# A change to a kernel

A Trainium2 kernel in Tile. Each change is traced through the code before it is run; then its result is given, and at the end why.

## The inputs

From the reference program:

~~~python
D_MODEL = 2048
BATCH = 1
SEQ = 512
DEPTH = 1
HEAD_DIM = 128
N_HEADS_SB = 8
N_HEADS_DSA = 8
N_IDX_HEADS = 16
IDX_DIM = 64
TOPK_MAX = 256
D_FF = 5632
CONV_WIDTH = 3
N_BUCKETS = 32
MAX_DISTANCE = 128
Q_BLOCK = 128
EPS = 1e-6
W_SB = N_HEADS_SB * HEAD_DIM
W_DSA = N_HEADS_DSA * HEAD_DIM
IN_SIZES = (W_SB, W_SB, W_SB, W_DSA, W_DSA, W_DSA,
            N_IDX_HEADS * IDX_DIM, IDX_DIM, N_IDX_HEADS, D_MODEL, D_MODEL)
P_IN = 3 * W_SB + 3 * W_DSA + N_IDX_HEADS * IDX_DIM + IDX_DIM + N_IDX_HEADS + 2 * D_MODEL
kernel_name = 'hybrid_stickbreak_dsa_convffn_block'
_drawn_inputs = setup_inputs
def setup_inputs(seed: int = 0) -> dict:
    key = jax.random.key(seed)
    ks = jax.random.split(key, 20)
    f32 = jnp.float32
    def nrm(k, shape, fan_in):
        return jax.random.normal(k, shape, f32) * fan_in ** -0.5
    return {
        'x': jax.random.normal(ks[0], (BATCH, SEQ, D_MODEL), f32),
        'c': jax.random.normal(ks[1], (BATCH, D_MODEL), f32),
        'w_ada': 0.5 * nrm(ks[2], (DEPTH, D_MODEL, 6 * D_MODEL), D_MODEL),
        'b_ada': 0.01 * jax.random.normal(ks[3], (DEPTH, 6 * D_MODEL), f32),
        'g_mix': 1.0 + 0.05 * jax.random.normal(ks[4], (DEPTH, D_MODEL), f32),
        'w_in': nrm(ks[5], (DEPTH, D_MODEL, P_IN), D_MODEL),
        'w_o_sb': nrm(ks[6], (DEPTH, W_SB, D_MODEL), W_SB),
        'w_o_dsa': nrm(ks[7], (DEPTH, W_DSA, D_MODEL), W_DSA),
        'w_out': nrm(ks[8], (DEPTH, D_MODEL, D_MODEL), D_MODEL),
        'rel_bias': 0.5 * jax.random.normal(ks[9], (N_BUCKETS, N_HEADS_DSA), f32),
        'g_ffn': 1.0 + 0.05 * jax.random.normal(ks[10], (DEPTH, D_MODEL), f32),
        'w_gate': nrm(ks[11], (DEPTH, D_MODEL, D_FF), D_MODEL),
        'w_up': nrm(ks[12], (DEPTH, D_MODEL, D_FF), D_MODEL),
        'conv_w': nrm(ks[13], (DEPTH, CONV_WIDTH, D_FF), CONV_WIDTH),
        'conv_b': 0.01 * jax.random.normal(ks[14], (DEPTH, D_FF), f32),
        'w_down': nrm(ks[15], (DEPTH, D_FF, D_MODEL), D_FF),
        'g_final': 1.0 + 0.05 * jax.random.normal(ks[16], (D_MODEL,), f32),
    }
def setup_inputs(seed=0):
    import zlib
    import numpy as np
    out = dict(_drawn_inputs(seed))
    spreads = {}
    factors = {'b_ada': 5.336, 'g_mix': 5.743, 'rel_bias': 4.001, 'g_ffn': 3.661, 'conv_b': 25.533}
    for name, (base, spread) in spreads.items():
        noise = np.random.default_rng([zlib.crc32(name.encode()), seed]).standard_normal(out[name].shape)
        drawn = base * np.exp(spread * noise) if base else spread * noise
        out[name] = __import__('jax').numpy.asarray(drawn.astype(out[name].dtype))
    for name, factor in factors.items():
        out[name] = (out[name] * factor).astype(out[name].dtype)
    return out
~~~

## The kernel

This version passes the check below. Parts that the changes do not touch are left out, as marked.

~~~python
import math
from contextlib import ExitStack
import numpy as np
import concourse.bass as bass
import concourse.tile as tile
from concourse import mybir
from concourse._compat import with_exitstack
from concourse.masks import make_identity
F32 = mybir.dt.float32
F32R = mybir.dt.float32r
AF = mybir.ActivationFunctionType
OP = mybir.AluOpType
S = 512
D = 2048
KT = D // 128
TT = S // 128
HD = 128
NH = 8
NIX = 16
DIX = 64
NSEL = 128
DFF = 5632
FT = DFF // 128
NB = 32
EPS = 1e-6
C_QSB, C_KSB, C_VSB = 0, 1024, 2048
C_QDS, C_KDS, C_VDS = 3072, 4096, 5120
C_QIX, C_KIX, C_GSB, C_GDS = 6144, 7168, 7248, 9296
SH1, SC1, GT1, SH2, SC2, GT2 = range(6)
FILL = -3.3e38
CAUSAL = -3.0e38
NEG = -1.0e30
TAB = 640
NSLOT = 63
AHEAD = 20
LEAD = 10
AHEAD = 10
SP0 = 22
GR = (1,2,2,2,2,2,2,2,1)
PLAIN = 4
DELAY = 3
IXY = 8
R0 = 1
R1 = 8
RT = 4
PD = 6
TKS = 0
TKN = 2
C0 = 2
RM = 1
ROOM = 3
ROOM2 = 5
DSF = 8
OP1 = 0
PW = 0
MPE = 'vvv'
MPF = 'vvv'
MPN = 3
DSK = 4
OSE = 'pppp'
MSE = 'vvvv'
PM = 'pppppv'
R1N = 4
HF = 1
SUP = 'vppp'
SUP1 = 'pppp'
SCE = 'vp'
# ... lines 68 to 80 stand in the diff
PK = 10
SC0 = 4
LS = 8
L0 = 1
BY_DMA = 14
def bucket_table():
    d = 511 - np.arange(TAB)
    n = np.maximum(d, 0)
    half = NB // 2
    nf = np.maximum(n, 1).astype(np.float32)
    big = half + (np.log(nf / np.float32(half)) / np.float32(math.log(128 / half)) * np.float32(NB - half)).astype(np.int32)
    b = np.where(n < half, n, np.minimum(big, NB - 1))
    return (np.arange(NB)[:, None] == b[None, :]).astype(np.float32)
@with_exitstack
def block_kernel(ctx, tc, x, c, w_ada, b_ada, g_mix, w_in, w_o_sb, w_o_dsa, w_out, rel_bias,
                 g_ffn, w_gate, w_up, conv_w, conv_b, w_down, g_final, buckets, out, dbg=None):
    nc = tc.nc
    x, w_ada, w_in, w_o_sb, w_o_dsa, w_out = x[0], w_ada[0], w_in[0], w_o_sb[0], w_o_dsa[0], w_out[0]
    w_gate, w_up, conv_w, w_down, out = w_gate[0], w_up[0], conv_w[0], w_down[0], out[0]
    def pool(name, bufs, space=None):
        kw = {} if space is None else {"space": space}
        return ctx.enter_context(tc.tile_pool(name=name, bufs=bufs, **kw))
    const = pool("const", 1)
    small = pool("small", 8)
    slots = pool("slots", NSLOT)
    wraw = pool("wraw", 4)
    wsp = pool("wsp", 3)
    psum = pool("psum", 8, bass.MemoryType.PSUM)
    dram = pool("dram", 1, bass.MemoryType.DRAM)
    ctx.enter_context(tc.manual_schedule())
    def T(dt=F32):
        return slots.tile([128, 512], dt, tag="slot", name="slot")
    def ps():
        return psum.tile([128, 512], F32, tag="ps", name="ps")
    def dump(name, ap):
        if dbg is not None:
            dbg(name, ap)
    steps = []
    units, raws, added_, summed_, parts, at = [], [], [], [], [], [0]
    def U(w, k0, nk, c0, nn, fn, early=False):
        steps.append(((w, k0, nk, c0, nn, early), fn))
        units.append(steps[-1][0])
    def US(w, k0, c0, fn, by_dma=False):
        steps.append(((w, k0, 4, c0, 256, "seven by dma" if by_dma else "seven"), fn))
        units.append(steps[-1][0])
    def UR(w, k0, c0, fn):
        steps.append(((w, k0, 2, c0, 512, "seven by dma"), fn))
        units.append(steps[-1][0])
    def F(fn):
        steps.append((None, fn))
    front, back, side, rate = [], [], [], [1, 1]
    credit = [0]
    def advance(q, n=1):
        while q and n > 0:
            try:
                next(q[0])
                n -= 1
            except StopIteration:
                q.pop(0)
    def drain(q):
        while q:
            advance(q)
    def seven_blocks(r, spec):
        w, k0, nk, c0, nn, kind = spec
# ... lines 145 to 148 left out
    def low_parts():
        while lows:
# ... lines 151 to 153 left out
    def load(spec):
        w, k0, nk, c0, nn, kind = spec
        raw = wraw.tile([128, 1792], F32, tag="raw", name="raw")
        if is_seven(spec):
            b, wb = seven_blocks(raw, spec)
# ... lines 159 to 162 left out
            return raw
        r = raw[:, 0:nk * nn]
        cols = c0 if isinstance(c0, tuple) else (c0,)
        m = nn // len(cols)
        for i, c in enumerate(cols):
# ... lines 168 to 170 left out
    def loaded_sums(r, spec):
        if spec[5] == "seven by dma":
            b, wb = seven_blocks(r, spec)
            for u in range(2):
                nc.gpsimd.dma_start(b[:, :, 2 + u], wb[:, :, u, 1 - u], accum_op=OP.add)
    def sums_of(r, spec):
        if not is_seven(spec):
            return
        b, _ = seven_blocks(r, spec)
# ... lines 180 to 183 left out
    def convert(r, spec):
        nn, kind = spec[4], spec[5]
        h = wsp.tile([128, 1792], F32R, tag="wh", name="wh")
        l = wsp.tile([128, 1792], F32R, tag="wl", name="wl")
        if is_seven(spec):
            nc.scalar.copy(h, r)
            nc.vector.tensor_sub(l, r, h.bitcast(F32))
            return tuple(v.rearrange("p (q b c) -> p q b c", q=spec[2] // 2, b=7) for v in (h, l))
        h, l = h[:, 0:r.shape[1]], l[:, 0:r.shape[1]]
        nc.scalar.copy(h, r)
# ... lines 194 to 198 left out
    def ahead():
        def loads(n):
            while len(raws) < min(n, len(units)):
                raws.append(load(units[len(raws)]))
        def sums(n):
            while len(summed_) < min(n, len(units)):
# ... lines 205 to 207 left out
        while len(parts) < min(at[0] + 3, len(units)):
            n = len(parts)
            loads(n + 4)
            while len(added_) < min(n + 3, len(units)):
                loaded_sums(raws[len(added_)], units[len(added_)])
                added_.append(True)
            sums(n + 2)
            parts.append(convert(raws[n], units[n]))
            raws[n] = None
    def run():
        for spec, fn in steps:
            if spec is None:
# ... lines 220 to 230 left out
    xn = [[T() for _ in range(4)] for _ in range(TT)]
# ... lines 232 to 237 left out
    for g in range(4):
        for t in range(TT):
# ... lines 240 to 245 left out
    def first_load(n):
        while len(first_raw) < min(n, len(first_cols)):
            k0, k1, k, nk = first_cols[len(first_raw)]
            raw = T().rearrange("p (k v n) -> p k v n", k=nk, v=2)
            for i in range(nk):
                nc.sync.dma_start(raw[:, i], wav2[:, k + i, SH1:SC1 + 1, 128 * k0:128 * k1])
            first_raw.append(raw)
# ... lines 253 to 283 left out
    def mm3(o, sh, sl, mh, ml, start, stop, skip=False):
        nc.tensor.matmul(o, lhsT=sh, rhs=mh, start=start, stop=False, skip_group_check=skip)
        nc.tensor.matmul(o, lhsT=sh, rhs=ml, start=False, stop=False, skip_group_check=skip)
        nc.tensor.matmul(o, lhsT=sl, rhs=mh, start=False, stop=stop, skip_group_check=skip)
    def proj_t(w, c0, nt, acts, done, k0=0, k1=KT, width=128, early=False, before=None):
        st = {}
        def go(h, l, kk, nk):
            if kk == k0:
                st["b"] = [ps() for _ in range(nt)]
            for k in range(kk, kk + nk):
                ah, al = acts[k]
                for n in range(nt):
                    c = slice(n * width, (n + 1) * width)
                    mm3(st["b"][n][0:width, :], h[:, k - kk, c], l[:, k - kk, c], ah, al, k == k0, k == k1 - 1)
            if kk + nk == k1:
                done(st["b"])
        for kk in range(k0, k1, 4):
            nk = min(4, k1 - kk)
            if before is not None:
                F(lambda kk=kk: before(kk))
            U(w, kk, nk, c0, nt * width, lambda h, l, kk=kk, nk=nk: go(h, l, kk, nk), early)
    def proj_n(w, c0, acts, done):
        st = {}
        def go(h, l, kk):
            if kk == 0:
                st["b"] = [ps() for _ in range(2)]
            for k in range(kk, kk + 4):
                ah, al = acts[k]
                for t in range(TT):
                    s = slice(128 * t, 128 * (t + 1))
                    o = st["b"][t // 2][:, 256 * (t % 2):256 * (t % 2) + 256]
                    mm3(o, ah[:, s], al[:, s], h[:, k - kk, :], l[:, k - kk, :], k == 0 and t % 2 == 0, k == KT - 1 and t % 2 == 1, True)
# ... lines 316 to 320 left out
    PRODUCTS["R"] = tuple((b, a) for a, b in PRODUCTS["L"])
    ROOMS = {"L": (6, 0, 5, 2, 3, 1, 4), "R": (6, 0, 5, 1, 3, 2, 4)}
    def room_of(banks, i):
        return banks[i // 2][:, 256 * (i % 2):256 * (i % 2) + 256]
    def right_sums(f0, f1, engines="ppvv"):
        t12, t34 = T(), T()
        a, b = slice(0, 256), slice(256, 512)
        e1, e3, e2, e4 = (nc.gpsimd if e == "p" else nc.vector for e in engines)
        e1.tensor_sub(t12[:, a], f1[:, b], f1[:, a])
        e3.tensor_sub(t34[:, a], f0[:, b], f1[:, b])
        e2.tensor_sub(t12[:, b], t12[:, a], f0[:, b])
        e4.tensor_add(t34[:, b], f0[:, a], t12[:, b])
        return t12, t34
    def right_parts(f0, f1, t12, t34, put, engines="vvv"):
        a, b = slice(0, 256), slice(256, 512)
        one = T(F32R)
        nc.scalar.copy(one[:, a], f1[:, a])
        nc.vector.tensor_sub(one[:, b], f1[:, a], one[:, a].bitcast(F32))
        res = [(one[:, a], one[:, b])]
        for t, e in zip((f0, t12, t34), engines):
            h, l = T(F32R), T(F32R)
            nc.scalar.copy(h, t)
# ... lines 343 to 345 left out
    def right_factors(f0, f1, put):
        right_parts(f0, f1, *right_sums(f0, f1), put)
    def seven_products(banks, left, right, first, last, form="L"):
        of_bank = [r // 2 for r in ROOMS[form]]
        for i, (a, b) in enumerate(PRODUCTS[form]):
            mm3(room_of(banks, ROOMS[form][i]), *left(a), *right[b], first and of_bank[i] not in of_bank[:i],
                last and of_bank[i] not in of_bank[i + 1:], True)
    def plain_products(banks, h, l, act, last):
        ah, al = act
        for i, u, t in ((0, 0, 0), (5, 0, 1), (2, 1, 0), (7, 1, 1)):
            c, s = slice(128 * u, 128 * u + 128), slice(256 * t, 256 * t + 256)
            mm3(room_of(banks, i), h[:, c], l[:, c], ah[:, s], al[:, s], False, last, True)
    def combine(banks, each=None, mixed=False):
        c0, c1, w = T(), T(), T()
        a, b = slice(0, 256), slice(256, 512)
        def two(x):
# ... lines 362 to 364 left out
        nc.scalar.copy(w[:, a], banks[3][:, a])
        nc.vector.tensor_add(two(c0), two(banks[0]), twice(w[:, a]))
        nc.vector.tensor_add(w[:, b], banks[2][:, a], c0[:, b])
        nc.vector.tensor_sub(c0[:, b], c0[:, b], banks[1][:, b])
        nc.vector.tensor_add(c0[:, b], banks[2][:, b], c0[:, b])
        if each is not None:
            each(0, c0)
        nc.vector.tensor_sub(two(c1), two(banks[1]), twice(w[:, b]))
        if mixed:
            nc.vector.tensor_add(c1[:, b], banks[3][:, b], c1[:, b])
        if each is not None:
            each(1, c1)
        return c0, c1
    def leave(banks):
        res = [T() for _ in range(4)]
        for i in (3, 0, 2, 1):
            n = 256 if i == 3 else 512
            nc.scalar.copy(res[i][:, 0:n], banks[i][:, 0:n])
        return res
    def combine_right(y0, y1, v, w):
        a, b = slice(0, 256), slice(256, 512)
# ... lines 386 to 392 left out
    def proj_seven(ws, factors, before=None, k1=KT, plain=None, k2=None, by_dma=False):
        st = [None] * len(ws)
        k2 = k1 if k2 is None else k2
        def go(h, l, i, k0):
            if k0 == 0:
                st[i] = [ps() for _ in range(4)]
# ... lines 399 to 408 left out
        for k0 in range(0, k1, 4):
            if before is not None:
                F(lambda k0=k0: before(k0))
            for i, (w, c0, _) in enumerate(ws):
# ... lines 413 to 416 left out
    def split(src, scale=1.0):
        h, l = T(F32R), T(F32R)
        nc.scalar.activation(h, src, AF.Copy, scale=scale)
        if scale == 1.0:
            nc.vector.tensor_sub(l, src, h.bitcast(F32))
        else:
            nc.vector.scalar_tensor_tensor(l, src, scale, h.bitcast(F32), op0=OP.mult, op1=OP.subtract)
        return h, l
# ... lines 425 to 428 left out
    def adas():
        todo = [(v, 512 * g, k) for v in (GT1, SC2, SH2, GT2) for g in range(4) for k in range(KT)]
        raw, ends = [], []
        def get(n):
            while len(raw) < min(n, len(todo)):
                v, c0, k = todo[len(raw)]
                raw.append(T())
                nc.sync.dma_start(raw[-1], wav[:, k, v * D + c0:v * D + c0 + 512])
        get(PD)
        for n, (v, c0, k) in enumerate(todo):
            s = c_act[:, k:k + 1]
            if k == 0:
                acc = T()
                nc.vector.tensor_scalar(acc, raw[n], s, None, op0=OP.mult)
            else:
                nc.vector.scalar_tensor_tensor(acc, raw[n], s, acc, op0=OP.mult, op1=OP.add)
            raw[n] = None
            if k == KT - 1:
                ends.append(gate2_rows(c0, acc) if v == GT2 else ada_end(v, c0, acc))
            if k % 2 == 1:
                get(n + 1 + PD)
# ... lines 450 to 452 left out
        for _ in range(2):
            advance(ends)
            yield
    def gate2_rows(c0, acc):
        ah, al = split(acc)
# ... lines 458 to 464 left out
        gt2_d.append(dram.tile([128, 512], F32, name=f"gt2_{len(gt2_d)}"))
# ... lines 466 to 476 left out
    def rstd_of(ssq, n):
        m = small.tile([128, n], F32, tag="rs", name="rs_m")
        nc.vector.tensor_scalar(m, ssq, 1.0 / D, EPS, op0=OP.mult, op1=OP.add)
# ... lines 480 to 486 left out
        nc.vector.tensor_scalar(u, u, -0.5, 1.5, op0=OP.mult, op1=OP.add)
# ... lines 488 to 490 left out
    def spread(r, both=False):
        pb = ps()
        for t in range(TT):
# ... lines 494 to 501 left out
    def modulate(tiles, rb, put):
        us = {}
        def first(i):
            src, s, _ = tiles[i]
# ... lines 506 to 508 left out
        for i, (_, _, sh) in enumerate(tiles):
# ... lines 510 to 517 left out
            else:
                nc.vector.scalar_tensor_tensor(l, u, sh, h.bitcast(F32), op0=OP.add, op1=OP.subtract)
# ... lines 520 to 523 left out
    def first_norm():
        nc.scalar.preload_act_table_set("sqrt_and_others")
        ssq = const.tile([128, TT, 4], F32, name="ssq")
        for g in range(4):
            for t in range(TT):
                junk = T()
                nc.scalar.activation(junk, xn[t][g], AF.Square, accum_out=ssq[:, t, g:g + 1])
            if g == 3:
                ss1 = const.tile([128, TT], F32, name="ss1")
                nc.vector.tensor_reduce(out=ss1, in_=ssq, op=OP.add, axis=mybir.AxisListType.X)
                r1 = rstd_of(ss1, TT)
            for d in range(4 * g, 4 * g + 4):
                pt = ps()
                for t in range(TT):
# ... lines 538 to 541 left out
                else:
                    nc.scalar.copy(xT[d], pt)
# ... lines 544 to 556 left out
    def first_ada():
        for n, (k0, k1, k, nk) in enumerate(first_cols):
# ... lines 559 to 562 left out
            for i in range(nk):
# ... lines 564 to 568 left out
                elif acc is None:
                    acc = T()[:, 0:256 * w].rearrange("p (v n) -> p v n", v=2)
                    nc.vector.tensor_scalar(acc, a, c, None, op0=OP.mult)
                else:
                    nc.vector.scalar_tensor_tensor(acc, a, c, acc, op0=OP.mult, op1=OP.add)
# ... lines 574 to 579 left out
    def hidden(k0, k1):
        while not fin:
            advance(back)
        p, acc, first = fin.pop(0)
        while late:
# ... lines 585 to 589 left out
        nc.vector.scalar_tensor_tensor(smix[:, k0:k1], modv[:, SC1 * KT + k0:SC1 * KT + k1], 1.0,
                                       vecs[:, 96 + k0:96 + k1], op0=OP.add, op1=OP.mult)
        for d in range(k0, k1):
# ... lines 593 to 595 left out
            if d == 0:
                y = T()
                nc.vector.tensor_scalar(y, u, s, b, op0=OP.mult, op1=OP.add)
# ... lines 599 to 605 left out
    def hidden_rest_():
        while rest:
# ... lines 608 to 612 left out
    def ix_rest(k0, k1):
        return [((C_QIX + 256, C_QIX + 768), 512, k0, k1, [(n, 128 * i, 128, False) for i, n in enumerate((2, 3, 6, 7))])] if k1 - k0 < 3 else \
               [(C_QIX + 128 * n, 256, k0, k1, [(n, 0, 128, False), (n + 1, 128, 128, False)]) for n in (2, 6)]
    def qk_first(k0, k1):
        return [((C_QSB, C_KSB), 512, k0, k1, [(n, 128 * i, 128, False) for i, n in enumerate(("q0", "q1", "k0", "k1"))])] if k1 - k0 < 3 else \
# ... lines 618 to 620 left out
    for gi, (k0, k1) in enumerate(GROUPS):
        us = ix_stay(k0, k1)
        for n, f in enumerate((ix_rest, qk_first)):
# ... lines 624 to 628 left out
    def evac(key, p, first, w):
        t = T()
        nc.scalar.copy(t[0:w, :], p)
# ... lines 632 to 635 left out
    def first_go(h, l, gi, k0, k1, tiles, end):
        for key, off, w, stay in tiles:
            if not stay:
                p = ps()[0:w, :]
            elif k0 == 0:
# ... lines 641 to 643 left out
            for k in range(k0, k1):
                mm3(p, h[:, k - k0, off:off + w], l[:, k - k0, off:off + w], *hT[k],
# ... lines 646 to 654 left out
    def spill(d1):
        for d in range(len(xT_d), min(d1, len(xr))):
            xT_d.append(dram.tile([128, 512], F32, name=f"xT{d}"))
# ... lines 658 to 660 left out
    def paced(gi, n):
        if gi + 1 == len(GROUPS):
            return
        steps_of[gi] = steps_of.get(gi, 0) + n
# ... lines 665 to 667 left out
        for _ in range(n + 1):
# ... lines 669 to 671 left out
    def start():
        nonlocal rate
        rate[0] = 0
        while len(raws) < 3:
# ... lines 676 to 680 left out
        while not fin:
# ... lines 682 to 686 left out
    F(start)
    spilled = 0
    for gi, (k0, k1) in enumerate(GROUPS):
        for i, (c0, nn, ka, kb, tiles) in enumerate(FIRST[gi]):
            end = i == len(FIRST[gi]) - 1
            if end and gi + 1 < len(GROUPS):
                F(lambda g=gi + 1: hidden(*GROUPS[g]))
            U(w_in, ka, kb - ka, c0, nn, lambda h, l, gi=gi, ka=ka, kb=kb, tiles=tiles, end=end: first_go(h, l, gi, ka, kb, tiles, end),
              "low later" if (gi, i) < (len(GROUPS) - 1, 1) else False)
            F(lambda d=k1 + 4: scaled(d))
            F(lambda d=spilled - SP0: spill(d))
            spilled += 1
    def first_end():
        rate[0] = 1
        while late:
            evac(*late.pop())
        spill(KT)
    F(first_end)
    ix = {}
    def indexer():
        qix = [None] * 8
        for n in (0, 1, 4, 5, "kw", 2, 3):
            if n == 2:
                yield
            if n == "kw":
                pk = part.pop(n)
                kih, kil = T(F32R), T(F32R)
                for r in (0, 64):
                    nc.scalar.copy(kih[r:r + 64, :], pk[0:64, :])
# ... lines 716 to 718 left out
                del pk
            elif n > 3:
                p, part[n] = part[n], T()
                nc.scalar.copy(part[n], p)
                del p
            else:
                qix[n] = split(part.pop(n))
        yield
        pw = ps()
        for t in range(TT):
            nc.tensor.transpose(pw[:, 16 * t:16 * (t + 1)], wix[:, 128 * t:128 * (t + 1)], ident[0:16, 0:16])
        wq = const.tile([128, TT, NIX], F32, name="wq")
        nc.vector.tensor_copy(wq, pw[:, 0:64].rearrange("p (t h) -> p t h", h=NIX))
        scores = [None] + [T() for _ in range(3)]
        for half in range(2):
            if half == 1:
                qix[0:4] = [None] * 4
                for n in range(4, 8):
                    qix[n] = split(part.pop(n))
                yield
            for i in range(1, TT):
                n = 128 * (i + 1)
                score = scores[i]
                for hh in range(8 * half, 8 * half + 8):
                    r = slice(64 * (hh % 2), 64 * (hh % 2) + 64)
                    qh, ql = qix[hh // 2]
                    q = slice(128 * i, 128 * (i + 1))
                    p = ps()
                    mm3(p[:, 0:n], qh[r, q], ql[r, q], kih[r, 0:n], kil[r, 0:n], True, True)
# ... lines 748 to 751 left out
                    else:
                        nc.vector.scalar_tensor_tensor(score[:, 0:n], t[:, 0:n], wq[:, i, hh:hh + 1], score[:, 0:n],
                                                       op0=OP.mult, op1=OP.add)
# ... lines 755 to 761 left out
    def top_keys(i, score):
# ... lines 763 to 770 left out
        if i == TT - 1:
            rate[0] = R1 / 4
    skew = []
    def distances():
        rb_s = const.tile([NB, NH], F32, name="rb_s")
        nc.sync.dma_start(rb_s, rel_bias)
        rev_d = dram.tile([NH, TAB], F32, name="rev_d")
# ... lines 778 to 791 left out
        for hd in range(NH):
            sk = dram.tile([128, TAB + 1], F32, name=f"skew{hd}")
# ... lines 794 to 809 left out
    def pv_mm(v, ah, al):
        o = ps()
        for j in range(TT):
            for m, (s, w) in enumerate(((v[0], ah), (v[0], al), (v[1], ah))):
                nc.tensor.matmul(o[:, 128 * j:512], lhsT=s[j], rhs=seg(w, j), start=j == 0 and m == 0, stop=j == TT - 1 and m == 2)
        t = T()
        nc.scalar.copy(t, o)
        od = dram.tile([128, 512], F32, name=f"o{len(o_d)}")
# ... lines 818 to 820 left out
    def sb_head(q, k, v, hd):
        qh, ql = q
        kh, kl = k
        z = [None] * TT
        uf = three()
        for j in (2, 3, 1, 0):
            n = 512 - 128 * j
            z[j] = ps()
            kk, qq = slice(128 * j, 128 * j + 128), slice(128 * j, 512)
            mm3(z[j][:, 0:n], kh[:, kk], kl[:, kk], qh[:, qq], ql[:, qq], True, True)
# ... lines 831 to 835 left out
        for j in (2, 3, 1, 0):
            t = seg(uf, j)
            nc.vector.scalar_tensor_tensor(t, z[j][:, 0:512 - 128 * j], 0.0, t, op0=OP.max, op1=OP.add)
# ... lines 839 to 844 left out
        for j in reversed(range(TT)):
            n = 512 - 128 * j
            nc.tensor.matmul(z[j][:, 0:128], lhsT=ident_r, rhs=past_r, start=False, stop=False, skip_group_check=True)
            for m, w in enumerate(sp):
                nc.tensor.matmul(z[j][:, 0:n], lhsT=tri_r, rhs=seg(w, j), start=False, stop=j == TT - 1 and m == 1,
                                 skip_group_check=True)
            for jj in range(j + 1, TT):
                for m, w in enumerate(sp):
                    nc.tensor.matmul(z[j][:, 128 * (jj - j):n], lhsT=ones_r, rhs=seg(w, jj), start=False,
                                     stop=jj == TT - 1 and m == 1, skip_group_check=True)
# ... lines 855 to 860 left out
    def ds_head(q, k, v, hd):
# ... lines 862 to 867 left out
        for i in range(TT):
# ... lines 869 to 872 left out
        sums = []
        for i in range(TT):
# ... lines 875 to 877 left out
            qq = slice(128 * i, 128 * i + 128)
            mm3(p[:, 0:n], qh[:, qq], ql[:, qq], kh[:, 0:n], kl[:, 0:n], True, True)
            mx = small.tile([128, 1], F32, tag="sm", name="mx")
            nc.vector.tensor_tensor_reduce(out=bm, in0=p[:, 0:n], in1=bm, scale=1.0, scalar=CAUSAL,
                                           op0=OP.add, op1=OP.max, accum_out=mx)
# ... lines 883 to 886 left out
            sums.append(sm)
        for i, sm in enumerate(sums):
# ... lines 889 to 895 left out
        for j in range(TT):
            p = ps()
            n = 512 - 128 * j
            for i in range(j, TT):
                nc.tensor.transpose(p[:, 128 * (i - j):128 * (i - j) + 128], seg(bms, 3 - i)[:, 128 * j:128 * j + 128], ident)
            nc.scalar.copy(seg(ah, j), p[:, 0:n])
# ... lines 902 to 906 left out
    def heads(cols, head):
        for pr in range(NH // 2):
            cq, ck, cvv = (c + 256 * pr for c in cols)
            st = {}
            def q_done(banks, st=st):
                st["q"] = [split(p, HD ** -0.5) for p in banks]
            def k_done(banks, st=st):
                st["k"] = [split(p) for p in banks]
            def v_done(banks, st=st, pr=pr):
                v = [split(p) for p in banks]
                for e in range(2):
                    vs = tuple([v[j // 2][m][:, 256 * (j % 2) + 128 * e:256 * (j % 2) + 128 * e + 128] for j in range(TT)]
                               for m in range(2))
                    front.append(head(st["q"][e], st["k"][e], vs, 2 * pr + e))
            if cq == C_QSB:
                F(lambda qd=q_done, kd=k_done: (qd([part.pop(f"q{n}") for n in range(2)]), kd([part.pop(f"k{n}") for n in range(2)])))
# ... lines 923 to 926 left out
    F(lambda: nc.scalar.preload_act_table_set("natural_log_exp_and_others"))
    F(lambda: front.append(indexer()))
    F(lambda: back.append(distances()))
    F(lambda: back.append(adas()))
    F(lambda: rate.__setitem__(0, R0))
# ... lines 932 to 934 left out
    def gate_done(tiles, n):
        for u, p in enumerate(tiles):
            t = T()
            nc.scalar.activation(t, p, AF.Sigmoid)
            sg_d[n + u] = dram.tile([128, 512], F32, name=f"sg{n + u}")
# ... lines 940 to 943 left out
    def hidden_factors():
        for m in range(KT // 2):
            while m == cap[0]:
# ... lines 947 to 953 left out
    F(lambda: side.append(hidden_factors()))
# ... lines 955 to 957 left out
    def plain_done():
        while len(rf) < RF0:
# ... lines 960 to 962 left out
    F(plain_done)
    def hidden_rest(k0):
        while len(rf) < min(KT // 2, k0 // 2 + 4):
# ... lines 966 to 977 left out
    def head_outputs(n0):
        raw = []
        def get():
            if len(raw) < NH:
                raw.append(T())
                nc.sync.dma_start(raw[-1], o_d[n0 + len(raw) - 1])
        get()
        get()
        yield
        for n in range(NH):
            oh[n0 + n] = split(raw[n])
            raw[n] = None
            get()
# ... lines 991 to 1002 left out
    def gated_outputs(ps_, n, second):
# ... lines 1004 to 1010 left out
        for u, y in enumerate(ys):
# ... lines 1012 to 1015 left out
    def merged():
        while len(mf) < KT // 2:
            if len(mf) < min(done[0], room[0]):
                i = 2 * len(mf)
                sums = right_sums(mg[i], mg[i + 1], MSE)
                yield
                right_parts(mg[i], mg[i + 1], *sums, mf)
                mg[i:i + 2] = [None, None]
            yield
    class Outputs:
        def __init__(self, n0):
            self.n0 = n0
        def __getitem__(self, k):
            while self.n0 + k not in oh:
                advance(side)
            return oh[self.n0 + k]
    def p_cols(n, second):
        F(lambda: sig_load(n + KT * second))
        proj_t(w_o_dsa if second else w_o_sb, 128 * n, 2, Outputs(NH * second),
               lambda b: front.append(gated_outputs(b, n, second)), k1=NH)
    F(lambda: side.append(merged()))
    F(lambda: back.append(conv_vectors()))
    for n in range(0, KT, 2):
        if n == KT - DSF:
            F(lambda: side.insert(0, head_outputs(NH)))
        p_cols(n, False)
    F(lambda: drain(back))
    F(lambda: [oh.pop(n) for n in range(NH)])
    for n in range(0, KT, 2):
        if n == KT - 2:
            F(lambda: room.__setitem__(0, ROOM2))
        p_cols(n, True)
    def merge_end():
        nc.vector.scalar_tensor_tensor(sffn, modv[:, SC2 * KT:SC2 * KT + KT], 1.0, vecs[:, 112:128], op0=OP.add, op1=OP.mult)
# ... lines 1050 to 1052 left out
    F(merge_end)
# ... lines 1054 to 1056 left out
    def out_done(banks, n0):
# ... lines 1058 to 1060 left out
        front.append(out_rest(combine(banks), xt, n0))
    def residual(y, xt, d):
        nc.vector.scalar_tensor_tensor(y, y, modv[:, GT1 * KT + d:GT1 * KT + d + 1], xt, op0=OP.mult, op1=OP.add)
        x1T.append(y)
    def out_rest(ys, xt, n0):
        for u, y in enumerate(ys):
            residual(y, xt[u], n0 + u)
        yield
        for d, y in enumerate(ys, n0):
# ... lines 1070 to 1075 left out
            if d < KEEP:
                x1T_d.append(dram.tile([128, 512], F32, name=f"x1T{d}"))
# ... lines 1078 to 1080 left out
    def out_last(banks):
# ... lines 1082 to 1090 left out
        combine(banks, each)
        second_norm(pb, rows, copies)
    last_xt = []
    def merged_rest(k0):
        while len(mf) < min(KT // 2, k0 // 2 + 2):
# ... lines 1096 to 1107 left out
    F(lambda: nc.scalar.preload_act_table_set("sqrt_and_others"))
# ... lines 1109 to 1117 left out
    def row_copies():
        order, pend = [(n, t) for n in range(4) for t in range(TT)], []
        def rows(k):
            for _ in range(k):
# ... lines 1122 to 1127 left out
        def copies(k, copy=nc.scalar.copy):
            for p, n, t in pend[0:k]:
                a = T()
                copy(a, p)
                x1_d[t, n] = dram.tile([128, 512], F32, name=f"x1_{t}_{n}")
                nc.sync.dma_start(x1_d[t, n], a)
            del pend[0:k]
        return copies, rows
    def second_norm(pb, rows, copies):
        def sums(i):
            for t in range(TT):
                nc.tensor.matmul(pb[:, TT * i + t:TT * i + t + 1], lhsT=sqs[i][:, 128 * t:128 * (t + 1)], rhs=ones[:, 0:1], start=True, stop=True)
        sums(0)
        rows(1)
        sums(1)
        rows(2)
        copies(C0, nc.vector.tensor_copy)
        sums(2)
# ... lines 1146 to 1148 left out
        ss2 = const.tile([128, TT], F32, name="ss2")
        nc.vector.tensor_reduce(out=ss2, in_=pb[:, 0:TT * n].rearrange("p (i t) -> p t i", t=TT), op=OP.add, axis=mybir.AxisListType.X)
        r2 = rstd_of(ss2, TT)
# ... lines 1152 to 1155 left out
        next(h2_gen[0])
        mf.clear()
    h2_gen = []
    def factors_two(pb2, rb2, rows, copies):
        us, ts = {}, {}
        def scale(m, engines):
            us[m] = T(), T()
            for i, (u, e) in enumerate(zip(us[m], engines)):
                (nc.gpsimd if e == "p" else nc.vector).tensor_mul(u, x1T[2 * m + i], rb2)
        def shift(m):
            for d, u in enumerate(us[m], 2 * m):
                nc.scalar.activation(u, u, AF.Identity, scale=sffn[:, d:d + 1], bias=modv[:, SH2 * KT + d:SH2 * KT + d + 1])
        us[0] = T(), T()
        nc.scalar.copy(rb2, pb2)
        for d, u in enumerate(us[0]):
            nc.vector.tensor_mul(u, x1T[d], pb2)
            nc.vector.tensor_scalar(u, u, sffn[:, d:d + 1], modv[:, SH2 * KT + d:SH2 * KT + d + 1], op0=OP.mult, op1=OP.add)
        scale(1, S1E)
        rows(R1N)
        ts[0] = right_sums(*us[0], "vvvv")
        right_parts(*us.pop(0), *ts.pop(0), h2)
        shift(1)
        copies(R1N)
        ts[1] = right_sums(*us[1], SUP1)
        scale(2, SCE)
        yield
        for m in range(1, KT // 2):
            right_parts(*us.pop(m), *ts.pop(m), h2)
            if m + 1 < KT // 2:
                shift(m + 1)
                ts[m + 1] = right_sums(*us[m + 1], SUP)
            if m + 2 < KT // 2:
                scale(m + 2, SCE)
            yield
            if m == RM:
                rows(16)
                copies(16)
        x1T.clear()
        yield
    def h2_ahead(k0):
        while len(h2) < min(KT // 2, k0 // 2 + HA):
            next(h2_gen[0])
        if k0 == 0 and HF:
            front.append(h2_gen[0])
    def conv_vectors():
        crow = T()[:, 0:256].rearrange("p (u a) -> p u a", u=2)
        cwv = conv_w.rearrange("j (a p) -> (j a) p", p=128)
        nc.sync.dma_start(crow[:, 0, :], cwv[0:128])
        nc.sync.dma_start(crow[0:4, 1, :], cwv[128:132])
        nc.sync.dma_start(crow[4:48, 1, :], conv_b[0].rearrange("(a p) -> a p", p=128))
        for _ in range(8):
            yield
        pv = ps()
        nc.tensor.transpose(pv[:, 0:128], crow[:, 0, :], ident)
        nc.tensor.transpose(pv[:, 128:176], crow[0:48, 1, :], ident[0:48, 0:48])
        nc.vector.tensor_copy(cvec, pv[:, 0:176])
    g_d = {}
    def conv(tiles, f0, put):
        ws = [[cvec[:, j * FT + f0 + u:j * FT + f0 + u + 1] for j in range(4)] for u in range(2)]
        for p, (_, _, w2, b) in zip(tiles, ws):
            put.append(T())
            nc.scalar.activation(put[-1], p, AF.Identity, scale=w2, bias=b)
        yield
        for a, p, (w0, w1, _, _) in zip(put, tiles, ws):
            nc.vector.scalar_tensor_tensor(a[:, 1:512], p[:, 0:511], w1, a[:, 1:512], op0=OP.mult, op1=OP.add)
            nc.vector.scalar_tensor_tensor(a[:, 2:512], p[:, 0:510], w0, a[:, 2:512], op0=OP.mult, op1=OP.add)
# ... lines 1222 to 1227 stand in the diff
            st["a"] = []
            front.append(conv(combine(banks), f0, st["a"]))
        def u_done(banks):
            front.append(gated(combine(banks)))
        def gated(ups):
            ts = st.pop("a")
            for t, p in zip(ts, ups):
                nc.vector.tensor_mul(t, t, p)
            yield
# ... lines 1237 to 1247 stand in the diff
    proj_seven(ffn[0], h2, h2_ahead)
    for n, (g, u) in enumerate(ffn[1:-2]):
        proj_seven([g], h2, by_dma=n >= BY_DMA)
        proj_seven([u], h2, by_dma=n >= BY_DMA)
    for i in range(2):
        proj_seven([ffn[-2 + i][0]], h2, by_dma=True)
    def left_start(k0):
        if k0 == LS:
            left_gen.append(left_factors())
            next(left_gen[0])
    proj_seven([ffn[-2][1]], h2, left_start, by_dma=True)
    proj_seven([ffn[-1][1]], h2, h2_end, by_dma=True)
    acc = {}
    ssf = const.tile([128, TT, 4], F32, name="ssf")
    gfb, gt2b, x1n = [], [], {}
    HOLD = 3
    def residuals(n, early=True):
        gt2b.append(T())
        nc.sync.dma_start(gt2b[n], gt2_d[n])
        gfb.append(T())
        nc.sync.dma_start(gfb[n], rows_of(g_final[512 * n:512 * (n + 1)]))
        for t in range(TT):
            s = T()
            nc.sync.dma_start(s, sum_d[t, n])
            x1n[t, n] = T()
            nc.sync.dma_start(x1n[t, n], x1_d[t, n])
            yield
            if early:
                nc.vector.tensor_mul(s, s, gt2b[n])
                nc.vector.tensor_add(x1n[t, n], x1n[t, n], s)
            else:
                sums_n[t, n] = s
    sums_n = {}
    def finish(t):
        part = small.tile([128, 1], F32, tag="sm", name="part")
        nc.vector.tensor_reduce(out=part, in_=ssf[:, t, 0:3], op=OP.add, axis=mybir.AxisListType.X)
        nc.vector.tensor_scalar(part, part, 1.0 / D, EPS, op0=OP.mult, op1=OP.add)
        yield
        last = ssf[:, t, 3:4]
        sq = small.tile([128, 1], F32, tag="sm", name="sq")
        nc.scalar.activation(sq, last, AF.Sqrt, scale=1.0 / D, bias=part)
        m = small.tile([128, 1], F32, tag="sm", name="m")
        nc.vector.scalar_tensor_tensor(m, last, 1.0 / D, part, op0=OP.mult, op1=OP.add)
        r = small.tile([128, 1], F32, tag="sm", name="r")
        nc.vector.reciprocal(r, sq)
        nc.vector.scalar_tensor_tensor(m, r, m, r, op0=OP.mult, op1=OP.mult)
        nc.vector.tensor_scalar(m, m, -0.5, 1.5, op0=OP.mult, op1=OP.add)
        nc.vector.tensor_mul(r, r, m)
        for n in (3, 0, 2, 1):
            y = acc[t, n]
            if n == 3:
                nc.vector.scalar_tensor_tensor(y, y, r, gfb[n], op0=OP.mult, op1=OP.mult)
            elif n == 1 and t == TT - 1:
                nc.vector.tensor_scalar(y, y, r, None, op0=OP.mult)
            else:
                nc.scalar.activation(y, y, AF.Copy, scale=r)
            nc.sync.dma_start(out[128 * t:128 * (t + 1), 512 * n:512 * (n + 1)], y)
        yield
    def y_done(p, t, n):
        acc[t, n] = T()
        nc.vector.tensor_mul(acc[t, n], p, gt2b[n])
    def y_parts(ys, n):
        def on(e):
            return nc.gpsimd if e == "p" else nc.vector
        def sums(t, y):
            acc[t, n] = y
            on(YE[0]).tensor_add(y, y, sums_n.pop((t, n)))
        def gated(t, y):
            on(YE[1]).tensor_mul(y, y, gt2b[n])
        def added(t, y):
            on(YE[2]).tensor_add(y, y, x1n.pop((t, n)))
        def squares(t, y):
            junk = T()
            nc.scalar.activation(junk, y, AF.Square, accum_out=ssf[:, t, n:n + 1])
        def scaled(t, y):
            on(YE[3]).tensor_mul(y, y, gfb[n])
        ops = (sums, gated, added, squares, scaled)
        for k in range(len(ops) + 1):
            if k > 0 or YE[4] == "y":
                yield
            for p in (1, 0):
                if 0 <= k - p < len(ops):
                    for t in (2 * p, 2 * p + 1):
                        ops[k - p](t, ys[t])
        yield
    def y_rest(t, n):
        a = acc[t, n]
        nc.vector.tensor_add(a, a, x1n.pop((t, n)))
        junk = T()
        nc.scalar.activation(junk, a, AF.Square, accum_out=ssf[:, t, n:n + 1])
        if n < 3:
# ... lines 1339 to 1388 stand in the diff
                f += [tuple(v[:, 256 * p + 128 * i:256 * p + 128 * (i + 1)] for v in hl[0]) for i in range(2)]
                for x in hl[1:]:
                    f += [tuple(v[:, 256 * i + 128 * p:256 * i + 128 * (p + 1)] for v in x) for i in range(2)]
                res.append(f)
            lf.append(res)
            yield
    def left_ahead(n):
        while len(lf) < min(n, NP):
            next(left_gen[0])
    N2 = NS2
    LASTN = (3, 3, N2 - 1)
    def down_chunk(i, n):
        m0, m1 = CHUNKS[i]
        st = {}
        def summed():
            for p in range(2):
                e = st.pop(p)
                combine_right(*e)
                if i == 2:
                    st["y"] = st.get("y", ()) + tuple(e[0:2])
                    continue
                for t, y in enumerate(e[0:2], 2 * p):
                    if i == 0:
                        sum_d[t, n] = dram.tile([128, 512], F32, name=f"sum_{t}_{n}")
                        nc.sync.dma_start(sum_d[t, n], y)
                    else:
                        nc.gpsimd.dma_start(sum_d[t, n], y, accum_op=OP.add)
                del e
                yield
            if i == 2:
                yield from y_parts(st["y"], n)
        def go(h, l, m):
            if m == m0:
                st["b"] = [[ps() for _ in range(4)] for _ in range(2)]
            left_ahead(m + 1)
            if i == 2 and m == m0:
                back.append(residuals(n, False))
            right = [(h[:, 0, b], l[:, 0, b]) for b in range(7)]
            for p in range(2):
                banks = st["b"][p]
                seven_products(banks, lambda a: lf[m][p][a], right, m == m0, m == m1 - 1, "R")
                if m == m1 - 1:
                    st[p] = leave(banks)
# ... lines 1432 to 1464 stand in the diff
                for t in range(TT):
                    banks[t, n] = ps()
        held.append((h, l, f))
        if FT - HOLD * STEP <= f < FT - STEP:
            return
        if f == FT - STEP:
            drain(front)
        for t in range(TT):
# ... lines 1473 to 1482 stand in the diff
            if f == FT - STEP:
                for _ in finish(t):
                    pass
        held.clear()
    for i in range(3):
        for n in range(LASTN[i] + 1):
            if (i, n) == (2, 0):
                F(lambda: nc.scalar.preload_act_table_set("sqrt_and_others"))
                F(lambda: rate.__setitem__(slice(0, 2), [1, FR]))
            down_chunk(i, n)
    for f in range(F0, FT, STEP):
        U(w_down, f, STEP, 512 * N2, 512 * len(PN), lambda h, l, f=f: down(h, l, f))
    run()
_INS = ['x', 'c', 'w_ada', 'b_ada', 'g_mix', 'w_in', 'w_o_sb', 'w_o_dsa', 'w_out', 'rel_bias', 'g_ffn',
        'w_gate', 'w_up', 'conv_w', 'conv_b', 'w_down', 'g_final']
def kernel(**inputs):
    import concourse.bacc as _bacc
    from concourse.bass_utils import run_bass_kernel_spmd as _run
    nc = _bacc.Bacc("TRN2", target_bir_lowering=False, num_devices=1)
    arrays = {f"in_{n}_dram": np.ascontiguousarray(inputs[n]) for n in _INS}
    arrays["in_buckets_dram"] = bucket_table()
    args = [nc.dram_tensor(n, a.shape, mybir.dt.from_np(a.dtype), kind="ExternalInput").ap() for n, a in arrays.items()]
    args.append(nc.dram_tensor("out_0_dram", (1, S, D), F32, kind="ExternalOutput").ap())
    with tile.TileContext(nc) as tc:
        block_kernel(tc, *args)
    r = _run(nc, [arrays], core_ids=[0])
    return r.results[0]["out_0_dram"]
~~~

## The check

Each version is built for the chip and then run in the instruction-level simulator with its race detector on. The run must end, and the outputs must be finite and agree with the reference within bounds. A version can fail by a data race, a semaphore race, a deadlock, NaN or inf, wrong values, a read of memory that it has not written, or a refusal by the build. The simulator fills memory that was never written with NaN and refuses most reads of bytes that still belong to an earlier tile. Tile gives a tile its slot at its first write; tiles of one tag take their slots in the order in which the code first writes them, while other ready work may be reordered; a deadlock over slots is found when the kernel is built.

## Change 1, to the kernel above

~~~diff
--- before.py
+++ after.py
@@ -68,13 +68,9 @@
 S1E = 'pp'
 HA = 2
 CH = (8,8,6)
-PA = 2
-PB = 2
 YE = 'vvvvn'
 FR = 1
 NS2 = 3
-LC = 8
-LC1 = 5
 ADP = 'vvvvvvvvvvvvvvvv'
 RF0 = 4
 CAPS = (0,0,0,0,1,1,1,2,2,3,4,4,5,6,7,8)
@@ -1222,6 +1218,19 @@
         yield
         for a in put:
             nc.scalar.activation(a, a, AF.Silu)
+    s_d = {}
+    def left_sums(m, g0, g1):
+        g0, g1 = (g.rearrange("k (p s c) -> k p s c", p=2, s=2) for g in (g0, g1))
+        a11, a21, a12, a22 = g1[:, :, 0], g1[:, :, 1], g0[:, :, 0], g0[:, :, 1]
+        s12, s34 = T(), T()
+        t1, t2, t3, t4 = (v[:, 256 * i:256 * (i + 1)].rearrange("k (p c) -> k p c", p=2) for v in (s12, s34) for i in range(2))
+        nc.vector.tensor_sub(t1, a21, a11)
+        nc.vector.tensor_sub(t2, t1, a22)
+        nc.vector.tensor_sub(t3, a22, a21)
+        nc.vector.tensor_add(t4, a12, t2)
+        for i, v in enumerate((s12, s34)):
+            s_d[m, i] = dram.tile([128, 512], F32, name=f"s{m}_{i}")
+            nc.sync.dma_start(s_d[m, i], v)
     def gate_up(f0):
         st = {}
         def g_done(banks):
@@ -1237,11 +1246,10 @@
             for u, t in enumerate(ts):
                 g_d[f0 + u] = dram.tile([128, 512], F32, name=f"g{f0 + u}")
                 nc.sync.dma_start(g_d[f0 + u], t)
+            left_sums(f0 // 2, *ts)
             yield
         return (w_gate, 128 * f0, g_done), (w_up, 128 * f0, u_done)
     def h2_end(k0):
-        if k0 == 0:
-            next(left_gen[0])
         h2[0:k0 // 2] = [None] * (k0 // 2)
         left_ahead(L0 * k0 // 4)
     ffn = [gate_up(f0) for f0 in range(0, FT, 2)]
@@ -1339,50 +1347,49 @@
             nc.gpsimd.tensor_mul(a, a, gfb[n])
     CHUNKS = [(sum(CH[:i]), sum(CH[:i + 1])) for i in range(len(CH))]
     NP = sum(CH)
-    lf, left_gen, sum_d = [], [], {}
+    lf, left_gen, sum_d, gsp = [], [], {}, {}
     def left_factors():
-        raw, sums = [], []
+        raw = []
         def get():
-            if len(raw) < NP:
-                raw.append((T(), T()))
-                for u in range(2):
-                    nc.sync.dma_start(raw[-1][u], g_d[2 * len(raw) - 2 + u])
-        def add():
-            m = len(sums)
+            m = len(raw)
             if m == NP:
                 return
-            g0, g1 = (g.rearrange("k (p s c) -> k p s c", p=2, s=2) for g in raw[m])
-            a11, a21, a12, a22 = g1[:, :, 0], g1[:, :, 1], g0[:, :, 0], g0[:, :, 1]
-            s12, s34 = T(), T()
-            t1, t2, t3, t4 = (v[:, 256 * i:256 * (i + 1)].rearrange("k (p c) -> k p c", p=2) for v in (s12, s34) for i in range(2))
-            nc.vector.tensor_sub(t1, a21, a11)
-            nc.vector.tensor_sub(t2, t1, a22)
-            nc.vector.tensor_sub(t3, a22, a21)
-            nc.vector.tensor_add(t4, a12, t2)
-            sums.append((s12, s34))
-        starts, ends_ = [c[0] for c in CHUNKS], [c[1] for c in CHUNKS]
+            g0, g1, s12, s34 = (T() for _ in range(4))
+            nc.sync.dma_start(g0, g_d[2 * m])
+            if m >= CHUNKS[2][0]:
+                nc.sync.dma_start(g1, g_d[2 * m + 1])
+            else:
+                nc.sync.dma_start(*(g.rearrange("k (p s c) -> k p s c", p=2, s=2)[:, :, 0] for g in (g1, g_d[2 * m + 1])))
+            nc.sync.dma_start(s12, s_d[m, 0])
+            nc.sync.dma_start(s34, s_d[m, 1])
+            raw.append((g0, g1, s12, s34))
+        def halves(g1, s):
+            one = T(F32R).rearrange("k (v p c) -> k v p c", v=2, p=2)
+            a = g1.rearrange("k (p s c) -> k p s c", p=2, s=2)[:, :, s]
+            nc.scalar.copy(one[:, 0], a)
+            nc.vector.tensor_sub(one[:, 1], a, one[:, 0].bitcast(F32))
+            return one
+        starts = [c[0] for c in CHUNKS]
         for m in range(NP):
             if m in starts:
                 get()
-                get()
                 yield
-                add()
-                yield
-            g0, g1 = raw[m]
-            one = T(F32R).rearrange("k (v p c) -> k v p c", v=2, p=2)
-            a11 = g1.rearrange("k (p s c) -> k p s c", p=2, s=2)[:, :, 0]
-            nc.scalar.copy(one[:, 0], a11)
-            nc.vector.tensor_sub(one[:, 1], a11, one[:, 0].bitcast(F32))
+            g0, g1, s12, s34 = raw[m]
+            one = halves(g1, 0)
             hl = []
-            for v in (g0,) + sums[m]:
+            for v in (g0, s12, s34):
                 hl.append((T(F32R), T(F32R)))
                 nc.scalar.copy(hl[-1][0], v)
                 nc.vector.tensor_sub(hl[-1][1], v, hl[-1][0].bitcast(F32))
+            if m >= CHUNKS[2][0]:
+                two = halves(g1, 1)
+                for t in range(TT):
+                    gsp[2 * m, t] = tuple(v[:, 128 * t:128 * (t + 1)] for v in hl[0])
+                    gsp[2 * m + 1, t] = tuple((two if t % 2 else one)[:, v, t // 2] for v in range(2))
             raw[m] = None
-            if m + 2 not in ends_ and m + 1 not in ends_:
+            del g0, g1, s12, s34, v
+            if m + 1 not in starts:
                 get()
-            if m + 1 not in ends_:
-                add()
             res = []
             for p in range(2):
                 f = [(one[:, 0, p], one[:, 1, p])]
@@ -1432,33 +1439,21 @@
                     st["b"][p] = banks = None
             if m == m1 - 1:
                 front.append(summed())
-            gone = m + 1 if n == LASTN[i] else m0
-            if i < 2 and n == 3 and m < m0 + 2:
-                next(left_gen[0])
-            elif len(lf) < min(m + LC1, gone + LC, m1 if n < LASTN[i] else NP):
-                left_ahead(len(lf) + 1)
+            if n == LASTN[i] and i < 2:
+                if m == m0:
+                    next(left_gen[0])
+                else:
+                    left_ahead(m1 + (m - m0 + 1) * 5 // 8)
+            elif n == 0:
+                left_ahead(min(m1, m + 4 if i == 0 else m0 + 5 + (m - m0 + 2) // 2))
         for m in range(m0, m1):
-            if i == 2 and n == N2 - 1:
-                F(lambda m=m: plain_ahead(m - m0))
             UR(w_down, 2 * m, 512 * n, lambda h, l, m=m: go(h, l, m))
-    gsp, graw = {}, {}
     F0 = 2 * (CH[0] + CH[1])
-    def plain_ahead(k):
-        g_ahead(F0 + PA * k // 2 - PB)
-    def g_ahead(n):
-        for f in range(F0, min(n + 3, FT)):
-            if f not in graw:
-                graw[f] = T()
-                nc.sync.dma_start(graw[f], g_d[f])
-        for f in range(F0, min(n + 1, FT)):
-            if f not in gsp:
-                gsp[f] = split(graw[f])
     banks = {}
     held, last = [], []
     PN = range(N2, 4)
     STEP = 2 // len(PN)
     def down(h, l, f):
-        g_ahead(f + STEP + 1)
         if f == F0:
             for n in PN:
                 back.append(residuals(n))
@@ -1473,10 +1468,9 @@
             for n in PN:
                 for wh, wl, ff in held:
                     for k in range(STEP):
-                        gh, gl = gsp[ff + k]
-                        s = slice(128 * t, 128 * (t + 1))
+                        gh, gl = gsp[ff + k, t]
                         c = slice(512 * (n - N2), 512 * (n - N2 + 1))
-                        mm3(banks[t, n], gh[:, s], gl[:, s], wh[:, k, c], wl[:, k, c], ff + k == F0, ff + k == FT - 1)
+                        mm3(banks[t, n], gh, gl, wh[:, k, c], wl[:, k, c], ff + k == F0, ff + k == FT - 1)
                 if f == FT - STEP:
                     y_done(banks[t, n], t, n)
                     y_rest(t, n)
~~~

### Trace

1. The diff, hunk by hunk.
 - Constants: `PA`, `PB`, `LC`, `LC1` go.
 - New `left_sums`: two "slot" tiles `s12, s34`, four VectorE ops, two DRAM tiles `s_d[m, i]`, stores on sync.
 - `gated` calls `left_sums(f0 // 2, *ts)`; `h2_end` loses one `next`.
 - `left_factors`: loads `g0, g1, s12, s34` per pair, half of `g1` for m < 16; for m >= 16 also makes `two` and fills `gsp[f, t]`.
 - `go` in `down_chunk`: new pacing; `plain_ahead` and `g_ahead` go.
 - `down`: reads `gsp[ff + k, t]`.

2. Do removed names still have readers? `LC`, `LC1`, `PA`, `PB`, `ends_`, `plain_ahead`, `g_ahead` and `graw` have printed uses only in lines removed with them. `sum_d` stays defined and `gsp` moves up to line `lf, left_gen, sum_d, gsp`. `del g0, g1, s12, s34, v` deletes names bound in the same trip; the `v` in each comprehension is its own. Closed.

3. Who writes `s_d`? `gated` for f0 = 0, 2, ..., 42 writes `s_d[0..21, 0..1]` and `g_d[0..43]`. The first read is `left_start` at k0 == 8 of `ffn[-2][1]`, which needs only m = 0. The reads of m = 20 and 21 come in the down stage, long after those generators entered `front`. Tile tracks the DRAM tile's write before its read. Closed.

4. Is an unwritten part of `g1` read? For m < 16 the load fills `[:, :, 0]`, that is token blocks 0 and 2. `halves(g1, 0)` reads just those. `halves(g1, 1)` runs only under `m >= CHUNKS[2][0]` = 16, where the whole tile was loaded. Closed.

5. Does `raw` stay in step? starts = [0, 8, 16].
 - m = 0: the first `get` makes raw[0]; after the conversion `m + 1 not in starts` makes raw[1].
 - m = 7: 8 is in starts, no get; m = 8 fetches raw[8] itself.
 - m = 21: `get` sees m == NP and returns. Closed.

6. Are the values right? The sums use the same four formulas on the same g tiles: t1 = a21 - a11, t2 = t1 - a22, t3 = a22 - a21, t4 = a12 + t2. In `gsp`, token block t = 2p + s: `hl[0]` sliced at 128t is block t of g0; `(two if t % 2 else one)[:, v, t // 2]` picks s = t % 2, p = t // 2 of g1. `down` covers f = 32, 34, ..., 42 with k = 0, 1; keys 32..43 exist for m = 16..21. All these tiles are F32R, as `split` made them. The new additions are on VectorE in SBUF, legal. Closed.

7. Slots in the gate/up stage. `h2` holds 8 x 7 = 56 tiles (`one` plus three h, l pairs). `left_start` used to load 4 tiles (two pairs), now 4 (one pair with its sums). The old `next` at k0 == 0 wrote two sum tiles; now `gated` writes two. The totals are near equal, and PE can run the next projection's already converted units and free `h2` tiles. Closed as far as the printed lines go.

8. Slots in chunks 0 and 1. Each `lf` entry is 7 tiles, so 8 entries hold 56. A slot comes back after the tile's last access. At the last m, `leave` writes 4 tiles for p = 0 and 4 for p = 1. Is 56 + 8 = 64 > 63 a deadlock? The first four make 60. `combine_right` on p = 0 works in its four tiles and leaves two, y0 and y1 (`e[0:2]` are stored); v and w free up, giving 58. The next four make 62. So it fits, and where y0 and y1 stay live, as in chunk 2 (`st["y"]`), the requirement is: tiles held before `leave`, plus 2, plus 4, at most 63, i.e. at most 57 held. The new pacing, `left_ahead(m1 + (m - m0 + 1) * 5 // 8)`, gives 9, 9, 10, 11, 11, 12, 13 for m = 1..7 while old entries expire, so about 53 at most there. Closed.

9. Slots in chunk 2, n = 0. Each entry now also has `two`, which `down` reads later: 8 tiles. Are all six made? At i = 1, n = 3, m = 15 `left_ahead(21)` runs; at i = 2, m = 16 `left_ahead(min(22, 21 + 1))` makes the sixth. So 6 x 8 = 48 are held; none expires during n = 0 or 1, since `lf` is read again at n = 2 (LASTN = 2) and `gsp` by `down`.
 `residuals(n, False)` adds gt2b, gfb, four `s` and four `x1n`: 10. With one step of `back` a unit it has written all ten within the six units; the body of `run` is left out, yet `rate` is set to `[1, FR]` = [1, 1].
 Held before `leave`: 58, one above the 57 of step 8. With y0, y1 and four more it is 64. Only `sums` in `y_parts` can free an `s` tile, and it is traced after `combine_right` of p = 1, which waits on the blocked copy. A reordering on VectorE might still save this trip.

10. Chunk 2, n = 1. `acc[t, 0]`, four tiles, lives until `finish` in `down`. Held: 48 + 4 + 10 = 62 of 63. `leave(banks)` for p = 0 needs four first writes; one gets a slot, the second waits. What could free a slot?
 - `s`, `x1n`, gt2b and gfb of n = 1 wait for the y tiles that come from this very `leave`.
 - `acc[t, 0]` waits for `finish`, after `down`.
 - `lf` waits for the products of n = 2, which need the PSUM banks: `st["b"]` takes all eight, and they come back only through `leave`.
 - `gsp` tiles wait for `down`.
 Nothing is left, so the cycle is closed without help from a reordering: p = 0 is not copied out, so `combine_right` cannot start.

11. Test of that count against the code before the change: entries of 7 tiles give 42 + 4 + 10 = 56 before `leave` at n = 1, within 57. The old `plain_ahead` made the splits of g only at n == N2 - 1, when the `lf` entries expire one by one. So the old code fits, by one tile. The new six `two` tiles take it to 62.

12. Remaining place: n = 2 and `down`. There the entries shrink to 4 tiles each (`hl[0]`, `one`, `two`), 24 in all, so that part has room. PSUM use is unchanged: two sets of four banks, then `banks[t, n]`.

13. Weighing. Data, indices, operand rules and DRAM ordering close. The slot pool does not: at i = 2, n = 1 the early-made `two` tiles fill the room that `leave` needs, with n = 0 already one tile over. The forecast is a deadlock over "slot" tiles, found at the build. What remains unsure is the pacing of `back` in the left-out body of `run`, which could spread the ten residual tiles later.

Verdict before the run: it deadlocks (chance of passing: 15 in 100).

### Result

The version deadlocked.

~~~text
DeadlockException: Deadlock detected!
Tile slot_31511 (needed by I-31517, InstTensorCopy from kernel.py::378) is waiting for a slot of tag 'slot' (without tag= or offset=, a tile's tag is its name) of pool 'slots' (bufs=63); all of that tag's slots are held by slot_30631, slot_30634, slot_30635, slot_30638, slot_30639, slot_30642, slot_30643, slot_30646, slot_30767, slot_30770, slot_30771, slot_30774, slot_30775, slot_30778, slot_30779, slot_30782, slot_30848, slot_30851, slot_30852, slot_30855, slot_30856, slot_30859, slot_30860, slot_30863, slot_30984, slot_30987, slot_30988, slot_30991, slot_30992, slot_30995, slot_30996, slot_ [cut]
Tile ps_31552 (needed by I-31588, InstMatmult from kernel.py::281) is waiting for a slot of tag 'ps' (without tag= or offset=, a tile's tag is its name) of pool 'psum' (bufs=8); all of that tag's slots are held by ps_31135, ps_31547, ps_31548, ps_31549, ps_31550, ps_31551, ps_31553, ps_31554.
If the tiles on a line above must be live at the same time, raise bufs= for their tag or give some of them another tag.
  line 1500, in kernel: with tile.TileContext(nc) as tc:
~~~

## Trying a fix

Step 9 found this fault: `slot_31511`, wanted by I-31517, is the 64th tile, the last copy of `leave` for p = 1. Old bank `ps_31135` therefore stays full and `ps_31552` waits. The holder list is cut. Deferring `two` also mends step 10's n = 1.

~~~diff
--- before.py
+++ after.py
@@ -1357,8 +1357,5 @@
             g0, g1, s12, s34 = (T() for _ in range(4))
             nc.sync.dma_start(g0, g_d[2 * m])
-            if m >= CHUNKS[2][0]:
-                nc.sync.dma_start(g1, g_d[2 * m + 1])
-            else:
-                nc.sync.dma_start(*(g.rearrange("k (p s c) -> k p s c", p=2, s=2)[:, :, 0] for g in (g1, g_d[2 * m + 1])))
+            nc.sync.dma_start(*(g.rearrange("k (p s c) -> k p s c", p=2, s=2)[:, :, 0] for g in (g1, g_d[2 * m + 1])))
             nc.sync.dma_start(s12, s_d[m, 0])
             nc.sync.dma_start(s34, s_d[m, 1])
@@ -1383,8 +1380,8 @@
                 nc.vector.tensor_sub(hl[-1][1], v, hl[-1][0].bitcast(F32))
             if m >= CHUNKS[2][0]:
-                two = halves(g1, 1)
                 for t in range(TT):
                     gsp[2 * m, t] = tuple(v[:, 128 * t:128 * (t + 1)] for v in hl[0])
-                    gsp[2 * m + 1, t] = tuple((two if t % 2 else one)[:, v, t // 2] for v in range(2))
+                for t in (0, 2):
+                    gsp[2 * m + 1, t] = tuple(one[:, v, t // 2] for v in range(2))
             raw[m] = None
             del g0, g1, s12, s34, v
@@ -1399,4 +1396,11 @@
                 res.append(f)
             lf.append(res)
+            yield
+        for m in range(CHUNKS[2][0], NP):
+            g1 = T()
+            nc.sync.dma_start(*(g.rearrange("k (p s c) -> k p s c", p=2, s=2)[:, :, 1] for g in (g1, g_d[2 * m + 1])))
+            two = halves(g1, 1)
+            for t in (1, 3):
+                gsp[2 * m + 1, t] = tuple(two[:, v, t // 2] for v in range(2))
             yield
     def left_ahead(n):
@@ -1445,4 +1449,6 @@
                 else:
                     left_ahead(m1 + (m - m0 + 1) * 5 // 8)
+            elif n == LASTN[i]:
+                next(left_gen[0])
             elif n == 0:
                 left_ahead(min(m1, m + 4 if i == 0 else m0 + 5 + (m - m0 + 2) // 2))
~~~

Before `leave` the count is 42 + 10 = 52 at n = 0 and 42 + 4 + 10 = 56 at n = 1, within 57. At n = 2 each unit's products free four sum tiles before `g1` and `two` take two, so the count falls. All six `two` exist before `down`. The risk is the overlap of the n = 1 and n = 2 residual tiles, paced by left-out lines, with more `lf` tiles kept than before the change; a pass is likely. Chance of passing: 83 in 100.

The patched version passed the check.

The pass bears out the count: with `two` made at n = 2, every `leave` of chunk 2 found its slots; the patched version was not run on a chip. The patch cures the fault for the check, keeping stored sums and shared splits. It gives up the load of `g1` as one whole tile and any unit of lead between that load and its split. The n = 2 overlap stayed a guess about left-out pacing; no hunk ran alone.

## Why change 1 failed

The deciding rule, from the message: a slot of the tag must come free before the write, and here everything that could free one came after the blocked copy.

Before the change, `plain_ahead` ran only at `n == N2 - 1`, so four of the twelve splits for `down` were made while the `lf` entries expired, and `g_ahead` in `down` made the other eight. An entry then held seven tiles at n = 0 and n = 1, not eight.

On a chip. The build stops while the instructions are being ordered, so no program exists and nothing reaches a chip.

The trace in hindsight. Step 9 decided it: its count, "With y0, y1 and four more it is 64", is exactly the copy that blocked.

Step 9 then hedges that "A reordering on VectorE might still save this trip"; none could, since `tc.manual_schedule()` keeps every engine in the order written.

Step 13 puts the fault "at i = 2, n = 1", but the blocked `leave` is that of n = 0, and n = 1 had only begun its products. Step 10's own stop, at p = 0's second copy, was never reached.

Steps 9 and 13 rest on the left-out body of `run` for the pace of `back`, and steps 8 and 9 on the left-out body of `combine_right`. The message fits both assumptions. Step 7 held: the gate/up stage had its slots before the build stopped in chunk 2. Step 12's room was not tested by the failing run; the patched version got through n = 2 and `down`, though it makes `two` at n = 2. Step 11 names only `plain_ahead` and passes over the eight old splits that `down` made; they came after n = 1 too, so its 56 stands.

To carry over. When a change makes tiles earlier in a pool shared by one tag, add up every live tile at the tightest later evacuation, here the second `leave` of each n, and ask what could free the last slot before the consumer of that same evacuation runs.
